# A change to a kernel

A Trainium2 kernel in raw Bass. Each change is traced through the code before it is run; then its result is given, and at the end why.

## The inputs

From the reference program:

~~~python
D_MODEL = 1024
BATCH = 1
SEQ = 512
DEPTH = 1
GRID_W = 64
CTX_LEN = 256
RMS_EPS = 1e-6
D_MIX = 2 * D_MODEL
HEAD_DIM = 64
SSD_WIDTH = D_MIX // 2
SSD_HEADS = SSD_WIDTH // HEAD_DIM
SSD_GROUPS = 4
SSD_HPG = SSD_HEADS // SSD_GROUPS
SSD_STATE = 128
SSD_CONV = 5
SSD_CHUNK = 128
SSD_CONV_DIM = SSD_WIDTH + 2 * SSD_GROUPS * SSD_STATE
HY_WIDTH = D_MIX - SSD_WIDTH
HY_HEADS = HY_WIDTH // HEAD_DIM
HY_ORDER = 2
HY_SHORT = 3
HY_EMB = 33
HY_BANDS = (HY_EMB - 1) // 2
HY_HIDDEN = 64
HY_TARGET = 1e-2
HY_FAST_DECAY = 0.3
HY_SLOW_DECAY = 1.5
HY_MAX_DECAY = math.log(HY_TARGET) / HY_FAST_DECAY
HY_MIN_DECAY = math.log(HY_TARGET) / HY_SLOW_DECAY
PEER_HEADS = 8
PEER_KEYS = 128
PEER_EXPERTS = PEER_KEYS * PEER_KEYS
PEER_TOPK = 16
PEER_DKEY = 256
PEER_BLOCK = 128
OFF_XBC = SSD_WIDTH
OFF_DT = OFF_XBC + SSD_CONV_DIM
OFF_HY = OFF_DT + 2 * SSD_HEADS
D_IN_PROJ = OFF_HY + (HY_ORDER + 1) * HY_WIDTH
DEPTH_2 = 2
N_EVEN = (DEPTH_2 + 1) // 2
N_ODD = DEPTH_2 // 2
def setup_inputs(seed=0):
    out = dict(first_inputs(seed))
    for name, value in second_inputs(seed + 1).items():
        if name != "x":
            out[name + "_2"] = value
    return out
def setup_inputs(seed=0):
    import zlib
    import numpy as np
    out = dict(_drawn_inputs(seed))
    spreads = {}
    factors = {'ssd_d': 2.803}
    for name, (base, spread) in spreads.items():
        noise = np.random.default_rng([zlib.crc32(name.encode()), seed]).standard_normal(out[name].shape)
        drawn = base * np.exp(spread * noise) if base else spread * noise
        out[name] = jnp.asarray(drawn.astype(out[name].dtype))
    for name, factor in factors.items():
        out[name] = (out[name] * factor).astype(out[name].dtype)
    return out
~~~

## The kernel

This version passes the check below. Parts that the changes do not touch are left out, as marked.

~~~python
import concourse.bass as bass
from concourse import mybir
from contextlib import ExitStack
import numpy as np
F32 = mybir.dt.float32
F32R = mybir.dt.float32r
U32 = mybir.dt.uint32
ALU = mybir.AluOpType
ACT = mybir.ActivationFunctionType
AX = mybir.AxisListType
NEG = -3.0e38
ALPHA = 4.0 ** 0.25
# ... lines 13 to 17 left out
        if who not in self.sems:
            self.sems[who] = self.ctx.enter_context(self.nc.semaphore("s_" + who))
        return self.sems[who]
    def on(self, who, *key):
        self.n[who] = self.n.get(who, 0) + 1
        self.mark(who, *key)
        return self.sem(who), 1
# ... lines 25 to 28 left out
    def mark(self, who, *key):
        if key:
            now = (who, self.n.get(who, 0))
            assert (self.dry and self.place.get(key, now) == now) or self.place[key] == now, key
            self.place[key] = now
    def at(self, *key):
        if self.dry and key not in self.place:
            return None, 0
        who, n = self.place[key]
        return self.sem(who), n
# ... lines 39 to 60 left out
    at, out = 0, {}
# ... lines 62 to 75 left out
class Program:
    def __init__(self, nc, T, ctx):
        self.nc, self.T = nc, T
        self.S = Signals(nc, ctx)
# ... lines 80 to 83 left out
        self.PS = [ctx.enter_context(nc.psum_tensor(f"ps{i}", [128, 512], F32)) for i in range(8)]
# ... lines 85 to 103 left out
        self.bank_of, self.before = {}, {}
# ... lines 105 to 111 left out
        at = self.top
# ... lines 113 to 115 left out
    def v(self, at, n):
        return self.A[:, at:at + n]
    def vr(self, at, n):
        if (at, n) not in self.rounded:
# ... lines 120 to 124 left out
        at, m = CST[name]
# ... lines 126 to 132 left out
    def pair(self, at, nt, w=512):
# ... lines 134 to 136 left out
        for i, use in enumerate(uses):
# ... lines 138 to 141 left out
        if use in self.before:
# ... lines 143 to 185 left out
    def group(self, t, outs, rhss, K, *key, need=None, k0=0, first=True, final=True):
        S = self.S
        for k in range(k0, K):
            u, j = divmod(self.cur["t"], 8)
# ... lines 190 to 214 left out
        S = self.S
# ... lines 216 to 222 left out
        S = self.S
# ... lines 224 to 227 left out
        S = self.S
# ... lines 229 to 231 left out
        S = self.S
# ... lines 233 to 235 left out
        S = self.S
# ... lines 237 to 239 left out
        S, nt = self.S, len(srcs)
# ... lines 241 to 248 left out
        S, nt = self.S, len(dsts)
# ... lines 250 to 253 left out
        S = self.S
# ... lines 255 to 264 left out
        S = self.S
# ... lines 266 to 287 left out
        S = self.S
# ... lines 289 to 295 left out
        S = self.S
# ... lines 297 to 299 left out
        S = self.S
# ... lines 301 to 307 left out
        S = self.S
# ... lines 309 to 315 left out
        S = self.S
# ... lines 317 to 331 left out
        S = self.S
# ... lines 333 to 337 left out
        S = self.S
# ... lines 339 to 371 left out
    def norm_apply_a(self, a, tag, dsts, shifts, parts):
        S = self.S
        for k in range(8):
            a.wait_ge(*S.at("scaled", tag, k))
            if shifts is None:
                self.part_hi(a, dsts[k], parts + 512 * k, 512, "whole", tag, k)
                continue
# ... lines 379 to 383 left out
        S = self.S
# ... lines 385 to 388 left out
        S = self.S
# ... lines 390 to 407 left out
        S = self.S
        t.wait_ge(*S.at("lo", u))
        at = self.wr0 + 2048 * (u % RW)
# ... lines 411 to 421 left out
    def softplus_a(self, a, x, e, tag):
        S = self.S
        a.activation(e, x, ACT.Abs).then_inc(*S.on("a"))
        a.wait_ge(*S.last("a"))
        a.activation(e, e, ACT.Exp, scale=-1.0).then_inc(*S.on("a", "softplus e", tag))
    def softplus_v(self, v, x, e, w, p, tag, parts=(0, 1, 2)):
        S = self.S
        on, last = S.on, S.last
# ... lines 430 to 451 left out
    def lay_first(self):
        self.top = self.base
        L = self.L1 = Area()
        L.CHX = self.al(4096)
        L.mark = self.top
        L.CHB, L.CHC = self.al(3072), self.al(2048)
        L.XTOK, L.BTOK, L.XDF, L.HS = self.al(6144), self.al(3072), self.al(4096), self.al(8192)
        L.WKB = self.al(2048)
        L.DT, L.AA, L.AC, L.DTE, L.ET, L.DW, L.S1, L.S2, L.S3 = (self.al(192) for _ in range(9))
        L.WDT = self.al(256)
        L.SCM, L.ROW, L.AL = self.al(256), self.al(1024), self.al(32)
        L.XN, L.XC, L.WK, L.SQ = L.HS, L.CHB, self.HX, L.HS
        self.top = L.mark
        L.XN2 = self.al(8192)
        self.top = L.AL + 32
        L.XR = [L.BTOK + 512 * k for k in range(6)] + [self.al(512), L.ROW]
        L.CBC, L.LATE, L.SUMS = 50472, (51496, 52584), 52520
        L.ACR, L.ACT = L.S1, L.XTOK + 4096
    def modmm_t(self, t, n, b, ks=range(8)):
        S, L = self.S, self.L1
        for k in ks:
            u, j = divmod(self.cur["t"], 8)
# ... lines 474 to 485 left out
        S, L = self.S, self.L1
# ... lines 487 to 491 left out
        S, L = self.S, self.L1
# ... lines 493 to 495 left out
        at = L.ROW + 512 * (n % 2)
        v.tensor_copy(self.v(at, 512), self.PS[b][:, :]).then_inc(*S.on("v", "modrow", n))
    def modset_v(self, v, n, b):
        S = self.S
# ... lines 500 to 504 left out
        S = self.S
# ... lines 506 to 514 left out
        S, L = self.S, self.L1
# ... lines 516 to 535 left out
    def pre_a(self, a):
        S, L, T = self.S, self.L1, self.T
# ... lines 538 to 542 left out
        a.activation(self.v(L.AL, 32), self.prm("a_log", 0, 32), ACT.Exp).then_inc(*S.on("a", "a exp"))
# ... lines 544 to 549 left out
        self.rstd_a(a, self.v(L.XTOK + 1024, 512), "x")
        self.rstd_a(a, self.v(L.XTOK + 2560, 256), "ctx")
# ... lines 552 to 562 left out
        for k in range(8):
            x, shift = self.v(L.BTOK + 256 * k, 256), self.v(self.MOD + 48 + k, 1)
            a.wait_ge(*S.at("scaled", "ctx", k))
            a.activation(self.vr(L.WKB + 256 * k, 256), x, ACT.Identity, bias=shift, scale=1.0).then_inc(*S.on("a"))
# ... lines 567 to 569 left out
    def pre_v(self, v):
        S, L = self.S, self.L1
# ... lines 572 to 579 left out
        r1, r2 = self.v(L.XTOK + 1024, 512), self.v(L.XTOK + 2560, 256)
# ... lines 581 to 617 left out
        S, L = self.S, self.L1
        v.scalar_tensor_tensor(out=self.v(L.CHX + 512 * k, 512), in0=self.H(k), scalar=self.col(0, k), in1=r1, op0=ALU.mult, op1=ALU.mult).then_inc(*S.on("v", "scaled", "x", k))
    def pre_lo_v(self, v, k):
        S, L = self.S, self.L1
        v.wait_ge(*S.at("shifted", "x", k))
        self.part_lo(v, "v", self.v(L.CHX + 512 * k, 512), L.XN + 512 * k, L.XN + 4096 + 512 * k, 512, "nlo", "x", k)
    def pre_g(self, g):
        S, L, T = self.S, self.L1, self.T
# ... lines 626 to 640 left out
        for k in range(8):
            g.wait_ge(*S.at("shifted", "ctx", k))
            self.part_lo(g, "g", self.v(L.BTOK + 256 * k, 256), L.WKB + 256 * k, L.XDF + 2048 + 256 * k, 256, "nlo", "ctx", k)
        self.end("g", "pre")
    def conv_s(self, s):
        S, L = self.S, self.L1
# ... lines 647 to 650 left out
    def conv_t(self, t):
        S, L, PS = self.S, self.L1, self.PS
        u0 = self.cur["t"] // 8
        self.cur["t"] += 16
        xn, ctx = self.pair(L.XN, 8), lambda k: (self.vr(L.WKB + 256 * k, 256), self.vr(L.XDF + 2048 + 256 * k, 256))
# ... lines 656 to 696 left out
    def conv_tiles(self, o):
        L = self.L1
        if o < 8:
            return L.CHX + 512 * o, L.XDF + 256 * o
# ... lines 701 to 704 left out
        S = self.S
# ... lines 706 to 717 left out
    def totok_v(self, v, o):
        S, L = self.S, self.L1
        b, b2 = 4 + 2 * (o % 2), 5 + 2 * (o % 2)
        dst, w, at = (L.XTOK, 1024, 128 * o) if o < 8 else (L.BTOK, 512, 128 * (o - 8))
# ... lines 722 to 725 left out
    def conv_v(self, v):
        S, L, PS = self.S, self.L1, self.PS
        self.after(v, "v", "pre")
        PB, AB = L.WK, L.WK + 2 * 776
# ... lines 730 to 735 left out
        for o in range(16):
            if o != 14:
                self.weights_v(v, 8)
            if o == 14:
# ... lines 740 to 742 left out
                v.tensor_copy(self.v(L.ACR, 512).rearrange("p (c j x) -> p c j x", c=4, j=4),
                              self.v(L.AC, 128).rearrange("p (c x) -> p c x", c=4).unsqueeze(2).to_broadcast([128, 4, 4, 32])).then_inc(*S.on("v", "sums repeated"))
# ... lines 745 to 747 left out
                v.wait_ge(*S.at("to end exp"))
                v.tensor_tensor(self.v(L.DW, 192), self.v(L.DTE, 192), self.v(L.DT, 192), ALU.mult).then_inc(*S.on("v", "to end weights"))
# ... lines 750 to 767 left out
            if o == 6:
                v.wait_ge(*S.at("a exp"))
# ... lines 770 to 773 left out
    def conv_a(self, a):
        S, L, PS = self.S, self.L1, self.PS
        self.after(a, "a", "pre")
        PB, AB = L.WK, L.WK + 2 * 776
        a.wait_ge(*S.at("xn stored"))
        for o in range(16):
# ... lines 780 to 799 left out
            if o == 13:
                a.wait_ge(*S.at("to end"))
                a.activation(self.v(L.ET, 192), PS[5][:, 0:192], ACT.Exp).then_inc(*S.on("a"))
                a.activation(self.v(L.DTE, 192), self.v(L.DTE, 192), ACT.Exp).then_inc(*S.on("a", "to end exp"))
# ... lines 804 to 809 left out
    def state(self, d, c):
        return self.L1.HS + 4096 * d + 1024 * c
    def state_after(self, d, c):
        if c >= 4:
            last = (5, 4)[d]
            return self.L1.WK + 2048 if c != last else self.state(d, 0 if d == 0 else 3)
        return self.state(d, c + 1 if d == 0 else c - 1)
    def states_g(self, g):
        S, L = self.S, self.L1
        g.wait_ge(*S.at("proj", 11))
        g.wait_ge(*S.at("to end weights"))
        self.weights_g(g, 96)
        for n, (d, c) in enumerate(self.WALK):
            if n >= 2:
                g.wait_ge(*S.at("state mm", n - 2))
            g.tensor_tensor(self.v(L.WKB + 1024 * (n % 2), 1024).rearrange("p (h q) -> p h q", h=16),
                            self.v(L.XTOK + 1024 * c, 1024).rearrange("p (h q) -> p h q", h=16),
                            self.v(L.DW + 32 * c + 16 * d, 16).unsqueeze(2).to_broadcast([128, 16, 64]), ALU.mult).then_inc(*S.on("g", "xw", n))
        self.end("g", "states")
        for c in (2, 1):
            x = self.v(L.XTOK + 1024 * c, 1024).rearrange("p (h q) -> p h q", h=16)
            g.wait_ge(*S.at("xdf", c))
            g.tensor_tensor(x, x, self.v(L.DT + 32 * c + 16, 16).unsqueeze(2).to_broadcast([128, 16, 64]), ALU.mult).then_inc(*S.on("g", "xd", c))
    def states_t(self, t):
        S, L = self.S, self.L1
        t.wait_ge(*S.at("conv in", 15))
        for n, (d, c) in enumerate(self.WALK):
            t.wait_ge(*S.at("xw", n))
            if n >= 2:
                t.wait_ge(*S.at("state", n - 2))
            for i in range(4):
                m = t.matmul(self.PS[2 * (n % 2) + i // 2][:, 256 * (i % 2):256 * (i % 2) + 256], self.v(L.BTOK + 512 * c + 128 * i, 128),
                             self.v(L.WKB + 1024 * (n % 2) + 256 * i, 256), start=True, stop=True)
            m.then_inc(*S.on("t", "state mm", n))
            if n == 1:
                t.wait_ge(*S.at("sums repeated"))
                for c in range(4):
                    m = self.tr(t, self.PS[7][:, 128 * c:128 * c + 128], self.v(L.ACR + 128 * c, 128))
                m.then_inc(*S.on("t", "sums turned"))
# ... lines 849 to 855 left out
    def states_v(self, v):
        S, L = self.S, self.L1
        self.after(v, "v", "conv")
        self.weights_v(v, 96)
        for n, (d, c) in enumerate(self.WALK):
            dst = self.state_after(d, c)
            before = None if n % 5 == 0 else self.state_after(*self.WALK[n - 1])
            for q in range(2):
                o, ps = self.v(dst + 512 * q, 512), self.PS[2 * (n % 2) + q][:, :]
                if before is None:
                    v.wait_ge(*S.at("state mm", n))
                    v.wait_ge(*S.last("v"))
                    v.tensor_copy(o, ps).then_inc(*S.on("v"))
                    continue
# ... lines 870 to 872 left out
                v.wait_ge(*S.at("state mm", n))
                v.wait_ge(*S.last("v"))
                v.tensor_tensor(o, o, ps, ALU.add).then_inc(*S.on("v"))
            S.mark("v", "state", n)
            if n == 7:
                v.wait_ge(*S.at("sums turned"))
                v.wait_ge(*S.at("state mm", 6))
# ... lines 880 to 885 left out
    def scaled_tokens_a(self, a, dst, c, d, key):
        L = self.L1
        for h in range(16):
            a.activation(self.v(dst + 1024 * c + 64 * h, 64), self.v(L.XTOK + 1024 * c + 64 * h, 64), ACT.Copy, scale=self.v(L.DT + 32 * c + 16 * d + h, 1)).then_inc(*self.S.on("a"))
        self.S.mark("a", key, c)
    def states_a(self, a):
        S, L = self.S, self.L1
        self.after(a, "a", "conv")
        self.weights_a(a, 96)
        for c in (0, 3, 2, 1):
            self.scaled_tokens_a(a, L.XDF, c, 0, "xdf")
        for c, n in ((0, 2), (3, 7)):
            a.wait_ge(*S.at("xw", n))
            a.wait_ge(*S.last("a"))
            self.scaled_tokens_a(a, L.XTOK, c, 1, "xd")
        self.end("a", "states")
    def prod_s(self, s):
        S, L = self.S, self.L1
# ... lines 904 to 910 left out
    SUMS = (3, 4, 5, 7)
    def prod_t(self, t):
        S, L, PS = self.S, self.L1, self.PS
        for o in range(8):
# ... lines 915 to 918 left out
                self.modtr_t(t, 6, 4)
                self.modmm_t(t, 7, 6)
            if o == 1:
                self.modtr_t(t, 7, 6)
            if o % 2 == 0:
                if g:
                    t.wait_ge(*S.at("cbm", g - 1))
                else:
                    t.wait_ge(*S.at("state", 9))
                for c in range(4):
                    m = t.matmul(PS[2][:, 128 * c:128 * c + 128], self.v(L.CHB + 768 * g + 128 * c, 128), self.v(L.CHC + 512 * g + 128 * c, 128), start=True, stop=True)
                m.then_inc(*S.on("t", "cb", g))
            for h in (2 * o, 2 * o + 1):
                for d in range(2):
                    n = 2 * h + d
                    if n == 0:
                        t.wait_ge(*S.at("sum rows"))
                    if n in (1, 2):
                        t.wait_ge(*S.at("modset", (6, 5)[n - 1]))
                    if n >= 4:
                        t.wait_ge(*S.at("decay", n - 4))
                        t.wait_ge(*S.at("decay min", n - 4))
                    rows = slice(32 * (n % 4), 32 * (n % 4) + 32)
                    one = self.cst("ident", 32 * (n % 4) + 16 * d + h, 1)[rows, :].to_broadcast([32, 128])
                    t.matmul(PS[self.SUMS[n % 4]][:, :], one, self.v(L.ACT, 512)[rows, :], start=True, stop=True).then_inc(*S.on("t", "sums", n))
# ... lines 944 to 988 stand in the diff
        self.weights_v(v, 32)
        self.modset_v(v, 6, 4)
        for o in range(8):
            g = o // 2
            if o == 1:
                self.modset_v(v, 7, 6)
            if o % 2 == 0:
                v.wait_ge(*S.at("cb", g))
                if g >= 2:
                    v.wait_ge(*S.at("weights", 8 * (g - 2) + 6))
                    v.wait_ge(*S.at("weights", 8 * (g - 2) + 7))
                for d in range(2):
                    cb = self.v(L.WKB + 1024 * (g % 2) + 512 * d, 512).rearrange("p (c t) -> p c t", c=4)
                    v.tensor_tensor(cb, PS[2][:, :].rearrange("p (c t) -> p c t", c=4),
                                    self.cst(("triF", "triB")[d]).unsqueeze(1).to_broadcast([128, 4, 128]), ALU.mult).then_inc(*S.on("v", "cbm d", g, d))
                S.mark("v", "cbm", g)
            for h in (2 * o, 2 * o + 1):
# ... lines 1006 to 1025 stand in the diff
        v.wait_ge(*S.at("products", 15))
        for k in (2, 3):
            self.gate_lo(v, "v", k)
# ... lines 1029 to 1034 stand in the diff
        v.wait_ge(*S.at("products", 2 * o + 1))
        v.scalar_tensor_tensor(out=y, in0=y, scalar=self.prm("ssd_d", o), in1=self.PS[o % 2][:, :], op0=ALU.mult, op1=ALU.add).then_inc(*S.on("v", "y", o))
    def prod_g(self, g):
        S, L = self.S, self.L1
        self.after(g, "g", "states")
        self.weights_g(g, 32)
        for o in range(8):
            q = o // 2
            for n in range(4 * o, 4 * o + 4):
# ... lines 1044 to 1053 stand in the diff
    def late_half(self, n):
        return self.L1.LATE[n % 2]
    def late_load(self, a, n):
        a.dma_start(self.v(self.late_half(n), 512), self.T["w_late"][n]).then_inc(*self.S.dma(f"late{n % 2}", "late load", n))
    def late_a(self, a, step):
        S, L = self.S, self.L1
        if step == 0:
            for k in range(8):
                a.wait_ge(*S.at("xn lo", k))
            a.dma_start(self.v(L.CBC, 1024), self.T["c_row"]).then_inc(*S.dma("crow", "c row"))
            for n in range(2):
                self.late_load(a, n)
        elif step == 1:
            a.wait_ge(*S.at("c row"))
            a.activation(self.v(L.CBC, 1024), self.v(L.CBC, 1024), ACT.Silu).then_inc(*S.on("a", "silu row"))
        else:
            for n in (2 * step - 4, 2 * step - 3):
                x = self.v(self.late_half(n), 512)
                a.wait_ge(*S.at("late product", n))
                a.activation(x, x, ACT.Copy, accum_out=self.v(L.SUMS + 16 * (n % 2) + n // 2, 1)).then_inc(*S.on("a", "late sum", n))
                if n < 30:
                    a.wait_ge(*S.at("late sum", n))
                    self.late_load(a, n + 2)
    def late_g(self, g, step):
        S, L = self.S, self.L1
        if step == 0:
            g.wait_ge(*S.at("silu row"))
        for n in (2 * step, 2 * step + 1):
            x = self.v(self.late_half(n), 512)
            g.wait_ge(*S.at("late load", n))
            g.tensor_tensor(x, x, self.v(L.CBC + 512 * (n % 2), 512), ALU.mult).then_inc(*S.on("g", "late product", n))
    def late_v(self, v):
        S, L = self.S, self.L1
        m, one, two = self.v(self.MOD + 32, 16), self.v(L.SUMS, 16), self.v(L.SUMS + 16, 16)
# ... lines 1088 to 1094 left out
        S, L = self.S, self.L1
# ... lines 1096 to 1098 left out
        S, L = self.S, self.L1
        e.wait_ge(*S.at("xn hi", k))
        self.part_lo(e, who, self.v(L.XR[k], 512), L.XN2 + 512 * k, L.XN2 + 4096 + 512 * k, 512, "xn lo", k)
    def gate_norm_t(self, t, q):
        if q >= 2:
            t.wait_ge(*self.S.at("ms", ("ssd", q - 2)))
        self.rms_t(t, 2, 512, self.L1.WK + 1024, ("ssd", q), 4 + q % 2)
    def gate_t(self, t):
        S, L, PS = self.S, self.L1, self.PS
        for o in range(8):
            if o < 2:
                t.wait_ge(*S.at("y", 6 + o))
            elif o == 2:
                t.wait_ge(*S.at("cbm", 3))
            elif o == 3:
                t.wait_ge(*S.at("decay", 30))
                t.wait_ge(*S.at("decay min", 30))
            else:
                t.wait_ge(*S.at("z", o - 4))
            self.group(t, [PS[o % 4][:, :]], [self.pair(L.XN2, 8)], 8, "z proj", o, need=[("xn lo", k) for k in range(8)] if o == 0 else None)
# ... lines 1119 to 1122 left out
    def gate_a(self, a):
        S, L, PS = self.S, self.L1, self.PS
        for o in range(9):
            q = o // 2
            if o < 8:
# ... lines 1128 to 1131 left out
                a.activation(self.v(L.WK + 512 * (o % 2), 512), PS[o % 4][:, :], ACT.Silu).then_inc(*S.on("a", "z", o))
# ... lines 1133 to 1135 left out
            if o % 2:
                if q:
                    a.wait_ge(*S.at("sqsum", ("ssd", q - 1), 1))
                self.rms_a(a, [self.v(L.CHX + 512 * i, 512) for i in (o - 1, o)], 512, L.WK + 1024, ("ssd", q), [("gated", o - 1), ("gated", o)])
            elif 0 < o < 8:
                self.rstd_a(a, self.v(L.WK + 2048 + 512 * ((q - 1) % 2), 512), ("ssd", q - 1))
# ... lines 1142 to 1144 left out
    def gate_v(self, v):
        S, L = self.S, self.L1
        for o in range(8):
# ... lines 1148 to 1150 left out
            v.tensor_tensor(y, y, self.v(L.WK + 512 * (o % 2), 512), ALU.mult).then_inc(*S.on("v", "gated", o))
# ... lines 1152 to 1158 left out
    def gate_r(self, q):
        return self.v(self.L1.WK + 2048 + 512 * (q % 2), 512)
# ... lines 1161 to 1163 left out
        S, L = self.S, self.L1
# ... lines 1165 to 1174 left out
    def lay_hyena(self):
        self.top = self.L1.mark + 8192
        L = self.L2 = Area()
        L.OS, L.HF, L.YF = self.L1.CHX, self.L1.mark, self.L1.mark + 4096
        L.VC, L.UT = self.al(4096), self.al(4096)
        L.WK, L.XP = self.al(1028), self.al(2048)
        L.TB, L.KW, L.M, L.H2 = self.al(8192), self.al(2048), self.al(1536), self.al(512)
        L.DEC, L.W3 = self.HX, self.HX + 2048
        L.ZP, L.W12 = L.KW, L.KW + 1536
        L.h, L.kk = self.v(L.KW + 1024, 512), self.v(L.KW + 512, 512)
        L.hs = [self.v(L.H2, 512), self.v(L.W3 + 1536, 512)]
        L.a, L.b, L.sm = (self.v(L.W3 + 512 * i, 512) for i in range(3))
        L.KWS, L.SQ = (L.OS, L.KW), L.OS + 2048
        L.ST = self.al(64)
# ... lines 1189 to 1194 left out
        L.norm = (0, 1, 2, 3)
        L.parts = [(L.HF + 512 * k, L.TB + 512 * k) for k in range(8)]
# ... lines 1197 to 1203 left out
        S, L = self.S, self.L2
# ... lines 1205 to 1207 left out
    def mlp_v(self, v, i):
        S, L = self.S, self.L2
# ... lines 1210 to 1219 left out
        for part in (6.28125, 0.0019350051879882812, 3.0199159819567e-07):
            v.wait_ge(*S.last("v"))
            v.scalar_tensor_tensor(out=h, in0=kk, scalar=-part, in1=h, op0=ALU.mult, op1=ALU.add).then_inc(*S.on("v"))
# ... lines 1223 to 1225 left out
        S, L = self.S, self.L2
# ... lines 1227 to 1229 left out
        S, L, T = self.S, self.L2, self.T
# ... lines 1231 to 1235 left out
    def short_t(self, t):
        S, L, PS = self.S, self.L2, self.PS
        t.wait_ge(*S.at("z", 6))
        for o in range(24):
            if o >= 3:
                t.wait_ge(*S.at("short in", o - 3))
            self.group(t, [PS[o % 3][:, :]], [self.pair(self.L1.XN2, 8)], 8, "short mm", o)
# ... lines 1243 to 1249 left out
    def turn_t(self, t, o):
        S, L = self.S, self.L2
# ... lines 1252 to 1257 left out
        for nt in range(4):
            q, m = divmod(nt, 2)
# ... lines 1260 to 1262 left out
        S, L = self.S, self.L2
# ... lines 1264 to 1266 left out
    def short_v(self, v):
        S, L = self.S, self.L2
        for i in range(2):
            for at in (0, 513):
                v.memset(self.v(L.WK + 514 * i + at, 1), 0.0).then_inc(*S.on("v"))
        v.wait_ge(*S.last("v"))
        for o in range(24):
# ... lines 1274 to 1283 left out
            dst, p = self.short_out(o), L.WK + 514 * (o % 2)
# ... lines 1285 to 1301 left out
        L = self.L2
        return self.v(L.VC + 512 * o if o < 8 else L.XP + 512 * (o % 4), 512)
    def short_a(self, a):
        S, L, T = self.S, self.L2, self.T
        for o in range(24):
# ... lines 1307 to 1310 left out
            a.activation(self.v(L.WK + 514 * (o % 2) + 1, 512), self.PS[o % 3][:, :], ACT.Copy).then_inc(*S.on("a"))
# ... lines 1312 to 1325 left out
    def load_filter(self, a, r):
        S, L, T = self.S, self.L2, self.T
        order, half = divmod(r, 2)
# ... lines 1329 to 1335 left out
        a.dma_start(self.v(L.DEC, 2048).rearrange("p (n c) -> p n c", n=4),
                    T["decay"][order].rearrange("(n p) c -> p n c", p=128)[:, :, 512 * half:512 * half + 512]).then_inc(*S.dma("dec", "filter decay", r))
    def short_g(self, g):
        S, L = self.S, self.L2
# ... lines 1340 to 1348 left out
    def filters_t(self, t, r):
        S, L = self.S, self.L2
        hh = L.H2 if r < 2 else L.W3 + 1536
        t.wait_ge(*S.at("filter sums", r))
# ... lines 1353 to 1355 left out
        for nt in range(4):
            for j, rows in enumerate((slice(0, 64), slice(64, 128))):
                ps = self.bank_t(t, "fil", r, 2 * nt + j)
                t.matmul(ps[:, :], self.v(hh + 128 * nt, 128)[rows, :], L.sm[rows, :], start=True, stop=True).then_inc(*S.on("t", "fil", r, 2 * nt + j))
    def sums_v(self, v, r):
        S, L = self.S, self.L2
# ... lines 1362 to 1364 left out
        S.mark("v", "filter sums", r)
    def filters_v(self, v, r, ids):
        S, L = self.S, self.L2
        v.wait_ge(*S.at("filter decay", r))
        if r:
            v.wait_ge(*S.at("ks", r - 1, 1, 3))
        for i in ids:
            nt, j = divmod(i, 2)
            if i < 8:
                v.wait_ge(*S.at("fil", r, i))
                v.tensor_tensor(self.v(L.HF + 2048 * j + 512 * nt, 512), self.ps("fil", r, i)[:, :], self.v(L.DEC + 512 * nt, 512), ALU.mult).then_inc(*S.on("v", "out", "fil", r, i))
                continue
# ... lines 1377 to 1382 left out
    def spectrum_t(self, t, x, r, f):
        S, L = self.S, self.L2
        order, half = divmod(r, 2)
# ... lines 1386 to 1400 left out
    def spectrum_a(self, a, r, f):
        S, L = self.S, self.L2
        if r:
            a.wait_ge(*S.at("product", r - 1, f))
# ... lines 1405 to 1409 left out
    def product_v(self, v, r, f, i):
        S, L = self.S, self.L2
        y = [self.v(L.YF + 1024 * q + 512 * f, 512) for q in range(4)]
        v.wait_ge(*S.at("us", r, f, i))
        for j, (k, o) in enumerate(self.PLAN[i]):
            ps, kw, n = self.ps("us", r, f, i)[:, :], self.v(L.KWS[f] + 512 * k, 512), 4 * (i - 1) + j
            v.wait_ge(*S.at("out", "ks", r, f, k))
            if i == 0:
# ... lines 1418 to 1420 left out
                continue
# ... lines 1422 to 1433 left out
        if i == 3:
            S.mark("v", "product", r, f)
    def product_g(self, g, r, f):
        S, L = self.S, self.L2
        y = [self.v(L.YF + 1024 * i + 512 * f, 512) for i in range(4)]
        for i in range(1, 4):
            for j, (k, o) in enumerate(self.PLAN[i]):
                n = 4 * (i - 1) + j
                if n % 3 == 2:
                    continue
# ... lines 1444 to 1447 left out
    def inverse_s(self, s, r):
        S, L = self.S, self.L2
        order, half = divmod(r, 2)
# ... lines 1451 to 1459 left out
        S, L = self.S, self.L2
# ... lines 1461 to 1472 left out
    def inverse_v(self, v, r):
        S, L = self.S, self.L2
        order, half = divmod(r, 2)
# ... lines 1476 to 1491 left out
    def turn2_a(self, a, o):
        S, L = self.S, self.L2
        vv, w = self.v(L.VC + 512 * o, 512), self.v(L.WK + 512 * (o % 2), 512)
# ... lines 1495 to 1500 left out
    def turn2_t(self, t, o):
        S, L = self.S, self.L2
        ps = self.bank_t(t, "ut", o)
        t.wait_ge(*S.at("u placed", o))
        for nt in range(4):
            m = self.tr(t, ps[:, 128 * nt:128 * nt + 128], self.v(L.WK + 512 * (o % 2) + 128 * nt, 128))
        m.then_inc(*S.on("t", "u turned", 1, o))
    def turn2_v(self, v, o):
        S, L = self.S, self.L2
# ... lines 1510 to 1514 left out
        S, L = self.S, self.L2
# ... lines 1516 to 1520 left out
        S, L = self.S, self.L2
# ... lines 1522 to 1528 left out
        S, L = self.S, self.L2
# ... lines 1530 to 1537 left out
        S, L = self.S, self.L2
# ... lines 1539 to 1541 left out
        S, L = self.S, self.L2
# ... lines 1543 to 1546 left out
        S, L = self.S, self.L2
# ... lines 1548 to 1552 left out
        S, L = self.S, self.L2
# ... lines 1554 to 1561 left out
        S, L = self.S, self.L2
# ... lines 1563 to 1567 left out
        S, L, T = self.S, self.L2, self.T
# ... lines 1569 to 1584 left out
        return tuple(self.vr(at, 512) for at in self.L2.parts[k])
    def long_t(self, t):
        S, L = self.S, self.L2
# ... lines 1588 to 1625 left out
        for o in range(4, 8):
            ps = self.bank_t(t, "wo", o)
            if o < 7:
                self.group(t, [ps[:, :]], [self.wo_rhs], 16, "wo", o)
                continue
# ... lines 1631 to 1635 left out
        S, L = self.S, self.L2
# ... lines 1637 to 1675 left out
        S, L = self.S, self.L2
# ... lines 1677 to 1718 left out
        S, L = self.S, self.L2
# ... lines 1720 to 1734 left out
        L = self.L3 = Area()
        L.HN = self.HR
        self.top = L.HN + 8192
        L.XT, L.ROWS, L.ACC = self.al(1024), self.al(6144), self.al(1024)
        L.DOT, L.COEF, L.GATE, L.IDX = (self.al(128) for _ in range(4))
        L.SP = self.al(4 * NT)
        shared = self.top
        L.ET = self.al(3 * NT)
        mark = self.top
        L.QT, L.SK, L.SC0, L.S2 = self.al(8192), self.al(256), self.al(4096), self.al(1024)
        L.V16, L.IF, L.I16 = self.al(1024), self.al(1024), self.al(128)
        L.SV, L.EG, L.GG = (self.al(256) for _ in range(3))
        L.CI = self.al(128)
        L.CA, L.CB = self.HX, self.HX + 2048
        L.CJ, L.M8 = L.CB, L.CB + 256
        self.top = mark
        L.STG, L.AB = self.al(12288), [self.HX, self.HX + 2048, self.al(2048), self.al(2048)]
        self.top = shared
        L.GB, L.AC, L.TM = self.al(12 * NT), self.al(32 * NT), self.HX
# ... lines 1754 to 1760 left out
        L.norm = (4, 5, 6, 3)
        L.steps, n = {}, 0
        for at, m in ([(("choices", i), 16 * (i + 1) // 3) for i in range(9)] + [(("gates", i), 48 + 28 * (i + 1) // 96) for i in range(96)]
                      + [(("later", r), 76 + r + 1) for r in range(LATER)]
                      + [(("second", x), min(90 + 38 * (x + 1) // 28, 128) if x < 30 else 128 + min(128, 128 * (x - 29) // 95)) for x in range(128)]):
# ... lines 1766 to 1769 left out
        S, L = self.S, self.L3
# ... lines 1771 to 1780 left out
    def rows_v(self, v, *at):
        S, L = self.S, self.L3
        for n in L.steps[at]:
            row, c = self.v(L.ROWS + 1024 * (n % 6), 1024), n % 128
            v.wait_ge(*S.at("row", n))
            if n < 128:
                v.scalar_tensor_tensor(out=row, in0=row, scalar=1.0, in1=self.v(L.XT, 1024), op0=ALU.mult, op1=ALU.mult,
                                       accum_out=self.v(L.DOT + c, 1)).then_inc(*S.on("v", "row used", n))
                continue
# ... lines 1790 to 1799 left out
        S, L = self.S, self.L3
# ... lines 1801 to 1811 left out
        S, L = self.S, self.L3
# ... lines 1813 to 1821 left out
        S, L = self.S, self.L3
# ... lines 1823 to 1828 left out
    def scores_t(self, t, n):
        S, L = self.S, self.L3
        q, tt = divmod(n, 4)
# ... lines 1832 to 1845 left out
    def topk_t(self, t):
# ... lines 1847 to 1849 left out
        for o in range(16):
            ps = self.bank_t(t, "q", o)
            if o == 0:
                self.group_pair(t, [ps[:, :], self.bank_t(t, "q", 1)[:, :]], self.pair(L.HN, 8), [("q", 0), ("q", 1)], [("nlo", "peer", k) for k in range(8)])
# ... lines 1854 to 1877 left out
    def topk_a(self, a):
# ... lines 1879 to 1894 left out
        for c in range(UT):
# ... lines 1896 to 1898 left out
            if c in self.EXP:
                a.wait_ge(*S.at("below", self.EXP[c]))
                a.activation(gg, gg, ACT.Exp).then_inc(*S.on("a", "gate exp", self.EXP[c]))
# ... lines 1902 to 1906 left out
    def best_v(self, v, what, tt, n, w, src, alt, val, idx, need):
        S = self.S
        part = lambda a, i: self.v(a + w * i, w)
        v8 = lambda i, r: self.v(val + 16 * i + 8 * r, 8)
        x8 = lambda i, r: idx[:, 16 * i + 8 * r:16 * i + 8 * r + 8]
        for i in range(n):
            if need is not None and i == 0:
                v.wait_ge(*S.at(*need))
            v.max(v8(i, 0), part(src, i)).then_inc(*S.on("v", "max", what, tt, i))
        for i in range(n):
            v.wait_ge(*S.at("max", what, tt, i))
            v.match_replace(part(alt, i), v8(i, 0), part(src, i), NEG).then_inc(*S.on("v", "without", what, tt, i))
        for i in range(n):
            v.max_index(x8(i, 0), v8(i, 0), part(src, i)).then_inc(*S.on("v"))
        for i in range(n):
            v.wait_ge(*S.at("without", what, tt, i))
            v.max(v8(i, 1), part(alt, i)).then_inc(*S.on("v", "max 2", what, tt, i))
        for i in range(n):
            v.wait_ge(*S.at("max 2", what, tt, i))
            v.max_index(x8(i, 1), v8(i, 1), part(alt, i)).then_inc(*S.on("v"))
        S.mark("v", "best", what, tt)
    def topk_v(self, v):
# ... lines 1929 to 1950 left out
        for tt in range(4):
# ... lines 1952 to 1980 left out
            v.wait_ge(*S.at("gate exp", tt))
# ... lines 1982 to 2325 left out
    def raw_gone(self, e, i, p, half):
        S = self.S
        e.wait_ge(*S.at("part lo", i, p, ("12", "22")[half]))
# ... lines 2329 to 2338 left out
    def tokens(self, x, k):
        L, part = self.L4, slice(256 * k, 256 * k + 256)
# ... lines 2341 to 2347 left out
    def token_sums(self, x):
# ... lines 2349 to 2353 left out
        part = lambda at: four(self.vr(at, 1024))
# ... lines 2355 to 2380 left out
    def product_t(self, t, i, p, x):
# ... lines 2382 to 2389 left out
        t.wait_ge(*S.at("part lo", i, p, x))
# ... lines 2391 to 2397 left out
        m.then_inc(*S.on("t", "product", i, p, x))
# ... lines 2399 to 2413 left out
    def operand_a(self, a, i, n):
# ... lines 2415 to 2418 left out
        if n >= 11:
            a.wait_ge(*S.at("product", i, *L.seven[n - 11]))
# ... lines 2421 to 2434 left out
    def gate_half_a(self, a, i, p, right):
# ... lines 2436 to 2440 left out
        else:
            a.wait_ge(*S.at("product", i, p, "12"))
            a.activation(h, self.ps("A", i, p)[:, 0:256], ACT.Silu).then_inc(*S.on("a", "silu", i, p, 0))
            S.mark("a", "out", "A", i, p)
    def hidden_a(self, a, i, f):
# ... lines 2446 to 2449 left out
        if f == 2:
            for x in ("s1", "s2", "s4"):
                a.wait_ge(*S.at("part lo", i, self.PAIRS - 1, x))
        if f in (5, 9, 13, 17):
            a.wait_ge(*S.at("product", i, self.PAIRS - 1, {5: "s2", 9: "s1", 13: "s3", 17: "22"}[f]))
# ... lines 2455 to 2462 left out
    def ffn_a(self, a, i, parts):
# ... lines 2464 to 2479 left out
        for m, (p, x) in enumerate(L.seven):
            if x == "11":
                a.wait_ge(*S.at("product", i, p, "11"))
# ... lines 2483 to 2496 left out
            if m in (128, 130):
                a.wait_ge(*S.at("product", i, *L.seven[m - 1]))
                self.weights_a(a, 8)
        self.gate_half_a(a, i, self.PAIRS - 1, 1)
        a.wait_ge(*S.at("product", i, *L.seven[131]))
# ... lines 2502 to 2507 left out
    def operand_v(self, v, i, n):
# ... lines 2509 to 2512 left out
        v.wait_ge(*S.at("part hi", i, p, x))
# ... lines 2514 to 2533 left out
    def quarter_v(self, v, i, p, x):
# ... lines 2535 to 2538 left out
        v.wait_ge(*S.at("product", i, p, x))
# ... lines 2540 to 2616 left out
    def half_sum_v(self, v, i, p, x):
# ... lines 2618 to 2625 left out
        if p and x != "s3":
            v.wait_ge(*S.at("part lo", i, p - 1, x))
# ... lines 2628 to 2868 left out
    def even_a(self, a):
# ... lines 2870 to 2888 left out
        a.activation(ym, r, ACT.Exp).then_inc(*on("a"))
# ... lines 2890 to 2895 left out
        a.activation(G(2), G(2), ACT.Exp, scale=-1.0).then_inc(*on("a", "forget exp"))
# ... lines 2897 to 2913 left out
        a.activation(self.v(L.EMC, 16), self.v(L.EMC, 16), ACT.Exp, scale=-1.0).then_inc(*on("a", "least divisors"))
# ... lines 2915 to 2917 left out
        for o in range(10):
# ... lines 2919 to 2922 left out
            for n in (2 * o - 4, 2 * o - 3) if o >= 2 else ():
                d = self.v(L.DW + 512 * (n % 4), 512 - 128 * (n % 4))
                a.wait_ge(*S.at("gap", n))
                a.activation(d, d, ACT.Exp, scale=-1.0).then_inc(*on("a", "decays", n))
# ... lines 2927 to 2945 left out
    def even_v(self, v):
# ... lines 2947 to 2972 left out
        v.wait_ge(*S.at("forget exp"))
# ... lines 2974 to 3177 left out
    def rwkv_a(self, a):
# ... lines 3179 to 3211 left out
        a.activation(e2, cu, ACT.Exp).then_inc(*on("a", "cum exp"))
# ... lines 3213 to 3215 left out
        a.activation(lw, lw, ACT.Exp).then_inc(*on("a", "cum before exp"))
        a.wait_ge(*S.at("ends"))
        a.activation(e2, cu, ACT.Exp, scale=-1.0).then_inc(*on("a", "cum exp neg"))
# ... lines 3219 to 3226 left out
    def rwkv_v(self, v):
# ... lines 3228 to 3256 left out
        for c in range(4):
            s = slice(512 * c, 512 * c + 512)
            v.wait_ge(*S.at("out", "lora w", c))
            v.tensor_scalar(lw[:, s], lw[:, s], float(-np.exp(-0.5)), None, ALU.mult).then_inc(*on("v"))
# ... lines 3261 to 3273 left out
        v.wait_ge(*S.at("cum exp"))
# ... lines 3275 to 3283 left out
        v.wait_ge(*S.at("cum before exp"))
# ... lines 3285 to 3288 left out
        v.wait_ge(*S.at("cum exp neg"))
# ... lines 3290 to 3501 left out
    def scan_s(self, s):
# ... lines 3503 to 3518 left out
        s.wait_ge(*S.at("state at", 7))
# ... lines 3520 to 3655 left out
    def gla_a(self, a, s):
# ... lines 3657 to 3659 left out
        if s == 2:
# ... lines 3661 to 3663 left out
            a.activation(e1, e1, ACT.Exp, scale=-1.0).then_inc(*on("a", "gla exp"))
        elif s == 4:
            a.wait_ge(*S.at("gla exp 1"))
# ... lines 3667 to 3670 left out
        elif s == 6:
            a.wait_ge(*S.at("gla cum"))
            a.activation(e1, bc, ACT.Exp).then_inc(*on("a", "gla cum exp"))
            a.wait_ge(*S.at("gtok v", 3))
            a.activation(e2, bc, ACT.Exp, scale=-1.0).then_inc(*on("a", "gla cum exp neg"))
        elif s == 8:
            a.wait_ge(*S.at("gla left"))
            a.activation(e1, e1, ACT.Exp).then_inc(*on("a", "gla left exp"))
# ... lines 3679 to 3703 left out
    def gla_v(self, v, s):
# ... lines 3705 to 3714 left out
        elif s in (3, 4):
            if s == 3:
                v.wait_ge(*S.at("gla exp"))
                v.tensor_scalar(e1, e1, 1.0, None, ALU.add).then_inc(*on("v", "gla exp 1"))
# ... lines 3719 to 3732 left out
        elif s == 7:
            v.wait_ge(*S.at("gla cum exp"))
# ... lines 3735 to 3739 left out
        elif s == 9:
            v.wait_ge(*S.at("linear back", "k"))
            v.wait_ge(*S.at("gla left exp"))
# ... lines 3743 to 3794 left out
    def chain_t(self, t):
# ... lines 3796 to 3801 left out
        for c in range(1, 7):
            ps = self.bank_t(t, "step", c)
            t.wait_ge(*S.at("state at", c))
# ... lines 3805 to 3811 left out
        t.wait_ge(*S.at("state at", 7))
# ... lines 3813 to 3865 left out
    def chain_v(self, v):
# ... lines 3867 to 3874 left out
        v.tensor_tensor(s4(1), h4[:, :, 0, :], pc[:, :, 0:1].to_broadcast([128, 4, 64]), ALU.mult).then_inc(*on("v", "state at", 1))
        for c in range(1, 7):
# ... lines 3877 to 3879 left out
            v.tensor_tensor(s4(c + 1), s4(c + 1), pc[:, :, c:c + 1].to_broadcast([128, 4, 64]), ALU.mult).then_inc(*on("v", "state at", c + 1))
# ... lines 3881 to 4037 left out
def constants():
# ... lines 4039 to 4067 left out
    decay = np.exp(-tl * deltas[None, :]).astype(f)
    decay = np.stack([decay[pos] for pos in places])
    decay[:, 0] *= 0.5
    return cst, dft, zpos, decay
def lay_out(I):
# ... lines 4073 to 4095 left out
    cst, dft, zpos, decay = constants()
# ... lines 4097 to 4147 left out
~~~

## The check

Each version is built for the chip and then run in the instruction-level simulator with its race detector on. The run must end, and the outputs must be finite and agree with the reference within bounds. A version can fail by a data race, a semaphore race, a deadlock, NaN or inf, wrong values, a read of memory that it has not written, or a refusal by the build. The simulator fills memory that was never written with NaN and refuses most reads of bytes that still belong to an earlier tile. The race detector takes semaphore waits and drains, with what follows from them, as order. Queue order serves between TensorE's matmuls and transposes, except in the row-tile case below; on another engine it does not order a compute instruction's write after an earlier compute instruction's read, whatever the distance. It also counts as data races, when nothing orders them, two engines on one PSUM bank and 32-partition quadrant, reads included; two matmuls from different row tiles of one tiling mode into one bank and quadrant; and two Pool instructions in which different Q7 cores both read or both write the same 16 partitions, the cores being counted from each operand's start partition. A wait on an engine's compute instruction covers its earlier compute instructions. Most reads of SBUF or PSUM bytes last written under another tensor's name are refused, padding included.

## Change 1, to the kernel above

~~~diff
--- before.py
+++ after.py
@@ -944,45 +944,56 @@
                 if h:
                     self.products_t(t, h - 1)
         self.products_t(t, 15)
-    def products_t(self, t, h):
+        self.products_t(t, 16)
+    def products_t(self, t, j):
         S, L, PS = self.S, self.L1, self.PS
-        o, hh = h // 2, h % 2
-        if hh == 0 and o >= 2:
-            t.wait_ge(*S.at("y", o - 2))
-        if h == 0:
+        pair = [n for n in (2 * j - 1, 2 * j) if 0 <= n < 32]
+        if j == 0:
             for c in range(4):
                 t.wait_ge(*S.at("xdf", c))
                 t.wait_ge(*S.at("xd", c))
-        for d in range(2):
-            t.wait_ge(*S.at("queries", 2 * h + d))
-            t.wait_ge(*S.at("weights", 2 * h + d))
+        for n in pair:
+            if n % 4 == 0 and n >= 8:
+                t.wait_ge(*S.at("y", n // 4 - 2))
+            t.wait_ge(*S.at("queries", n))
+            t.wait_ge(*S.at("weights", n))
         for c in range(4):
-            out = PS[o % 2][64 * hh:64 * hh + 64, 128 * c:128 * c + 128]
-            for d in range(2):
-                i = (2 * h + d) % 4
-                t.matmul(out, self.v((L.XDF, L.XTOK)[d] + 1024 * c + 64 * h, 64), self.v(L.WK + 2048 + 512 * i + 128 * c, 128), start=d == 0, stop=False)
-                m = t.matmul(out, self.v(self.state(d, c) + 64 * h, 64), self.v(L.WK + 512 * i + 128 * c, 128), start=False, stop=d == 1)
-        m.then_inc(*S.on("t", "products", h))
+            for part in range(2):
+                for n in pair:
+                    h, d = divmod(n, 2)
+                    out = PS[h // 2 % 2][64 * (h % 2):64 * (h % 2) + 64, 128 * c:128 * c + 128]
+                    if part == 0:
+                        t.matmul(out, self.v((L.XDF, L.XTOK)[d] + 1024 * c + 64 * h, 64), self.v(L.WK + 2048 + 512 * (n % 4) + 128 * c, 128), start=d == 0, stop=False)
+                        continue
+                    m = t.matmul(out, self.v(self.state(d, c) + 64 * h, 64), self.v(L.WK + 512 * (n % 4) + 128 * c, 128), start=False, stop=d == 1)
+                    if c == 3:
+                        m.then_inc(*S.on("t", "product", n))
+                        if d:
+                            S.mark("t", "products", h)
     def prod_a(self, a):
         S, L, PS = self.S, self.L1, self.PS
         self.after(a, "a", "states")
         self.weights_a(a, 32)
         a.activation(self.stat(4)[:, 0:1], self.cst("one1"), ACT.Exp).then_inc(*S.on("a"))
-        for o in range(8):
-            for n in range(4 * o, 4 * o + 4):
-                ea, dm = self.v(L.WK + 512 * (n % 4), 512), self.v(L.WK + 2048 + 512 * (n % 4), 512)
+        for n in range(33):
+            if n < 32:
                 a.wait_ge(*S.at("sums", n))
                 if n >= 4:
-                    a.wait_ge(*S.at("products", n // 2 - 2))
-                a.activation(ea, PS[self.SUMS[n % 4]][:, :], ACT.Exp).then_inc(*S.on("a", "decay", n))
-                a.wait_ge(*S.at("decay min", n))
-                a.activation(dm, dm, ACT.Exp).then_inc(*S.on("a", "decay exp", n))
+                    a.wait_ge(*S.at("product", n - 4))
+                a.activation(self.v(L.WK + 512 * (n % 4), 512), PS[self.SUMS[n % 4]][:, :], ACT.Exp).then_inc(*S.on("a", "decay", n))
+            if n:
+                self.decay_a(a, n - 1)
         a.wait_ge(*S.at("cb", 3))
         for k in range(8):
             a.wait_ge(*S.at("xn back", k))
             if k == 6:
                 a.wait_ge(*S.at("queries", 31))
             self.part_hi(a, self.v(L.XR[k], 512), L.XN2 + 512 * k, 512, "xn hi", k)
+    def decay_a(self, a, n):
+        S, L = self.S, self.L1
+        a.wait_ge(*S.at("decay min", n))
+        dm = self.v(L.WK + 2048 + 512 * (n % 4), 512)
+        a.activation(dm, dm, ACT.Exp).then_inc(*S.on("a", "decay exp", n))
     def prod_v(self, v):
         S, L, PS = self.S, self.L1, self.PS
         self.after(v, "v", "states")
@@ -1006,20 +1017,20 @@
                 for d in range(2):
                     n = 2 * h + d
                     dm = L.WK + 2048 + 512 * (n % 4)
-                    v.wait_ge(*S.at("decay", n))
+                    v.wait_ge(*S.at("sums", n))
                     if n >= 4:
-                        v.wait_ge(*S.at("products", h - 2))
+                        v.wait_ge(*S.at("product", n - 4))
                     for c in range(4):
                         v.tensor_scalar(self.v(dm + 128 * c, 128), PS[self.SUMS[n % 4]][:, 128 * c:128 * c + 128], self.v(L.AC + 32 * c + 16 * d + h, 1), 0.0,
                                         ALU.subtract, ALU.min).then_inc(*S.on("v"))
                     S.mark("v", "decay min", n)
-                    if d:
-                        v.wait_ge(*S.at("decay exp", n))
-                        v.tensor_tensor(self.v(dm, 512), self.v(dm, 512), self.v(L.WKB + 1024 * (g % 2) + 512, 512), ALU.mult).then_inc(*S.on("v", "weights", n))
+                    if n:
+                        self.weigh(v, "v", n - 1)
                 if h == 0:
                     self.modrow_v(v, 7, 6)
-                if h and h % 2 == 0:
-                    self.y_v(v, h // 2 - 1)
+                if h >= 3 and h % 2:
+                    self.y_v(v, (h - 3) // 2)
+        self.weigh(v, "v", 31)
         v.wait_ge(*S.at("queries", 31))
         for k in (0, 1):
             self.gate_lo(v, "v", k)
@@ -1029,6 +1040,15 @@
         self.y_v(v, 7)
         for k in (5, 6):
             self.gate_lo(v, "v", k)
+    def weigh(self, e, who, n):
+        S, L = self.S, self.L1
+        if who != ("v" if n % 2 else "g"):
+            return
+        g, d = n // 8, n % 2
+        dm = self.v(L.WK + 2048 + 512 * (n % 4), 512)
+        e.wait_ge(*S.at("cbm", g))
+        e.wait_ge(*S.at("decay exp", n))
+        e.tensor_tensor(dm, dm, self.v(L.WKB + 1024 * (g % 2) + 512 * d, 512), ALU.mult).then_inc(*S.on(who, "weights", n))
     def y_v(self, v, o):
         S, L = self.S, self.L1
         y = self.v(L.CHX + 512 * o, 512)
@@ -1044,10 +1064,8 @@
                 ea, dm = self.v(L.WK + 512 * (n % 4), 512), self.v(L.WK + 2048 + 512 * (n % 4), 512)
                 g.wait_ge(*S.at("decay", n))
                 g.tensor_tensor(ea, ea, self.v(L.CHC + 512 * q, 512), ALU.mult).then_inc(*S.on("g", "queries", n))
-                if n % 2 == 0:
-                    g.wait_ge(*S.at("cbm", q))
-                    g.wait_ge(*S.at("decay exp", n))
-                    g.tensor_tensor(dm, dm, self.v(L.WKB + 1024 * (q % 2), 512), ALU.mult).then_inc(*S.on("g", "weights", n))
+                if n:
+                    self.weigh(g, "g", n - 1)
         g.wait_ge(*S.at("products", 15))
         for k in (4, 7):
             self.gate_lo(g, "g", k)
~~~

### Trace

1. The hunks, in order.
 - prod_t tail and products_t: calls now run j=0..16. Round j takes n=2j-1 and n=2j, writing PS[0]/PS[1] halves; a new signal "product" n is added and "products" h becomes a mark.
 - prod_a: one loop of n=0..32. The exp of the sums (banks 3, 4, 5, 7 into WK) waits "product" n-4; the exp of dm is delayed by one step into decay_a.
 - prod_v: the wait before decay min changes from "decay" n to "sums" n, and "products" becomes "product" n-4. weigh runs one step late, and y_v moves to odd h.
 - weigh: new helper, odd n on Vector, even n on GpSimd.
 - prod_g: weigh one step late.

2. Orders of issue: can the rounds wait for ever? At tensor round h the queue emits sums 2h and 2h+1, each after "decay" n-4 and "decay min" n-4, then products_t(h-1), which needs queries and weights of 2h-3 and 2h-2. At h=5: sums 10 and 11 need decay 6, 7 and min 6, 7; products_t(4) needs weights 7 and 8. Weight 8 on GpSimd needs "decay exp" 8, which ScalarE issues after decay 9. Decay 9 needs sums 9 (round 4) and product 5 (round 4, j=3). Weight 7 on Vector comes after min 8, which needs product 4 (j=2). Nothing depends on a later round.

3. Ends of the pipeline. First: j=0 has pair [0] only, needing weight 0, which GpSimd does after queries 1. Last: j=16 has [31]. weigh(31) is issued after Vector's loop, decay_a(31) runs at n=32, and the final GpSimd weigh is n=30, issued at n=31. "product" counts 0..31, each once, and "products" h is marked when d=1 at c=3. The `m.then_inc` sits inside `if c == 3`, after part 1. This closes.

4. y and the output banks. n=8 waits y 0; y_v(0) runs at h=3 after min 7, and waits "products" 1, that is product 3 (j=2). n=28 waits y 5, which is issued at h=13 after min 27. At h=15, y_v(6) waits products 13 (n=27, j=14), which needs weights 27 and 28 and no later Vector work: weigh 27 was issued at n=28. The y waits do not block.

5. Buffer reuse on dm and WKB. dm slot n%4 is rewritten by min n after product n-4, which waited on weights n-4. Does cbm g overwrite a mask still in use? It waits weights 8(g-2)+6 and +7; at g=2 these are 6 and 7, and Vector issued weigh 7 at n=8, after cbm 2 was due. The order inside Vector matters here: cbm 2 is issued at o=4, which is h=8, n=16. weigh 7 was issued at n=8, h=4. So it is ahead, and no self-wait arises.

6. The sums banks: who reads PS[SUMS[n%4]]? ScalarE: `a.wait_ge(*S.at("sums", n))`, then `a.activation(..., PS[self.SUMS[n % 4]][:, :], ACT.Exp)`. Vector: `v.wait_ge(*S.at("sums", n))`, then `v.tensor_scalar(..., PS[self.SUMS[n % 4]][:, 128 * c:128 * c + 128], ...)`. Before the change Vector waited "decay" n, so its four reads followed ScalarE's read. Is there now any other chain between the two?
 For n=0: both wait only for sums 0 in bank 3. ScalarE reads all 128 partitions; Vector reads the same bank on all quadrants. Vector's earlier waits at o=0 ("cb" 0) come from the tensor queue and involve no decay. ScalarE waits for "decay min" 0 only in decay_a(0), which comes after decay 0 and after decay 1. So neither read waits on the other.
 For n=9: ScalarE's decay 9 follows decay_a(7), hence min 7. Vector's min 9 follows min 8 and weigh 7, hence decay exp 7. Both wait product 5. Decay 9 and min 9 remain unordered in bank 4.
 For n=31: decay 31 in bank 7 follows min 29, and min 31 follows decay exp 29; again unordered.
 The Trainium skill's PSUM page says ScalarE read with VectorE read on one bank and quadrant raises a collision, and the check counts reads as well. The suspicion is followed to a failure: a PSUM bank conflict at n=0, independent of schedule.

7. Accumulation in the output banks. For head h, d=0 belongs to round j=h and d=1 to round j=h+1. In round h each c issues a `start=d == 0` matmul into columns 128c of the head's 64-partition half. The PSUM page says such a matmul clears the written bits of the whole 2 KiB bank on the quadrants written, leaving data. So the start at c=1 clears c=0's bits, and after c=3 only columns 384..511 have bits set.
 In round h+1, d=1 writes c=0 with start=False onto clear bits, which overwrites the d=0 part; c=1 and c=2 likewise. Only c=3 adds both. Formerly both directions of one c finished before the next c's start. On a chip the y outputs would lose the forward direction for three chunks: finite but wrong.

8. Operands of the new code. GpSimd's weigh touches SBUF only. The products matmuls contract over full 128 rows, so no row tiles differ, and interleaved heads use different partition halves. The two-head interleave inside a round raises no conflict of its own.

9. Weighing. Two faults stand. The bank conflict between ScalarE and Vector has no ordering edge at any n and is met at n=0, during the run. The lost partial sums come later, in the products. The forecast is that the race detector reports first, on bank 3.

Verdict before the run: it fails with a data race (chance of passing: 2 in 100).

### Result

The version failed with a data race.

~~~text
PsumBankConflict: PSUM bank conflict (core 0): DVE READ(ps3) and the earlier Activation READ(ps3) both use PSUM bank 3, partitions 0-31, and nothing orders them: the earlier instruction is Activation instruction #230 and engine DVE is only synchronized with Activation instructions through #228.
Prior Instruction I-36558 : ACT Activation wait:S[s_t]>=97 out=[dt.float32@A_49_set+12320:[[53100, 128], [1, 512]]] in=[dt.float32@ps3_set:[[512, 128], [1, 512]], 0, 1, 0] func=ActivationFunctionType.Exp  update:S[s_a]++1
Current Instruction I-27275 : DVE TensorScalarPtr wait:S[s_t]>=97 out=[dt.float32@A_49_set+14368:[[53100, 128], [1, 128]]] in=[dt.float32@ps3_set:[[512, 128], [1, 128]], dt.float32@A_49_set+49568:[[53100, 128], [1, 1]], 0] op0=AluOpType.subtract reverse0=False op1=AluOpType.min reverse1=False apply_transpose=False is_tensor_scalar_addr=False is_scalar_tensor_tensor=False is_tensor_tensor_scan=False negate_second_output=False  update:S[s_v]++1
~~~

## Trying a fix

Step 6 found the reported race: bank 3 is `PS[self.SUMS[0]]`; Activation #230 and DVE wait only for `s_t` 97, and DVE is synchronized through #228. `decay` n must precede `decay min` n. Step 7's lost sums need one start and stop per head.

~~~diff
--- before.py
+++ after.py
@@ -964,7 +964,7 @@
                     out = PS[h // 2 % 2][64 * (h % 2):64 * (h % 2) + 64, 128 * c:128 * c + 128]
                     if part == 0:
-                        t.matmul(out, self.v((L.XDF, L.XTOK)[d] + 1024 * c + 64 * h, 64), self.v(L.WK + 2048 + 512 * (n % 4) + 128 * c, 128), start=d == 0, stop=False)
+                        t.matmul(out, self.v((L.XDF, L.XTOK)[d] + 1024 * c + 64 * h, 64), self.v(L.WK + 2048 + 512 * (n % 4) + 128 * c, 128), start=d == 0 and c == 0, stop=False)
                         continue
-                    m = t.matmul(out, self.v(self.state(d, c) + 64 * h, 64), self.v(L.WK + 512 * (n % 4) + 128 * c, 128), start=False, stop=d == 1)
+                    m = t.matmul(out, self.v(self.state(d, c) + 64 * h, 64), self.v(L.WK + 512 * (n % 4) + 128 * c, 128), start=False, stop=d == 1 and c == 3)
                     if c == 3:
                         m.then_inc(*S.on("t", "product", n))
@@ -1018,5 +1018,5 @@
                     n = 2 * h + d
                     dm = L.WK + 2048 + 512 * (n % 4)
-                    v.wait_ge(*S.at("sums", n))
+                    v.wait_ge(*S.at("decay", n))
                     if n >= 4:
                         v.wait_ge(*S.at("product", n - 4))
~~~

Vector reads each sums bank after ScalarE; `decay` n needs only min n-2 and product n-4, so no cycle forms. The start at c=0 clears the head's half bank, so later chunks first overwrite and the second direction adds. Each new head waits for y before clearing its bank. The remaining risks are two heads' groups open in opposite halves of one bank, and hazards in left-out lines. Chance of passing: 85 in 100.

The patched version passed the check.

The pass confirms that both sums readers can share a bank in turn, without deadlock. The patch cures the collision and gives up only the overlap of the two reads; staggered rounds and late weighing stay. No run tested the start or stop hunk alone, and no chip ran the patched version. Two forecast phrases need correction. "Needs only min n-2 and product n-4" omits `sums` n. "Each new head waits for y" holds from head 4 on: the even head has the wait, and the odd head follows it in TensorE's queue. Heads 0 to 3 have no earlier y to wait for. The PSUM page measures no effect of `last_mm` on trn2, so only the start hunk restores the sums there.

## Why change 1 failed

The check's rule decides: two engines on one PSUM bank and quadrant, reads included, need an order. The Trainium skill's PSUM page states the same for hardware. Before the change, Vector's `v.wait_ge(*S.at("decay", n))` supplied that order. The second rule, also from that page, is that a start clears a whole bank's written bits on its quadrants; earlier, each chunk's two directions finished before the next start.

On a chip. That page measures ScalarE-read with VectorE-read collisions as error 1004 with wrong data in the readers. This kernel on a chip was not run.

The trace in hindsight. The forecast of the failure was right, by the right cause. Step 6 decided it; its orderings for n=9 and n=31 recount correctly.

One phrase is false: step 5, "Vector issued weigh 7 at n=8, after cbm 2 was due". Cbm 2 is issued at n=16, so weigh 7 comes before it, as that step then says.

Step 7's second fault was never seen in a run: the failing run stopped at the collision, and the patched version already carried its cure. It holds by the PSUM page's bank-wide clear. The pass of the patched version fits steps 2 to 4, which found no deadlock.

To carry over. When a wait on one engine's PSUM read is moved back to the matmul that both engines await, look for another edge between the two reads of that bank and quadrant. When accumulation groups in one bank are split across rounds, recheck which `start` clears whose bits.
